# Scheduling of the attention layer's value projection against the first pair's score maxima and query normalisation, with two load-balancing moves to VectorE

A Trainium2 kernel in Tile, reviewed for correctness before it was run.

## The reference

~~~python
import jax, jax.numpy as jnp
from jax import lax
import numpy as np
D_MODEL = 1024
BATCH = 1
SEQ = 512
DEPTH = 2
GRID_W = 64
CTX_LEN = 256
N_MIXERS = 2
N_ATTN_LAYERS = (DEPTH + 1) // 2
N_SSD_LAYERS = DEPTH // 2
EPS = 1e-6
HEAD_DIM = 64
N_HEADS = D_MODEL // HEAD_DIM
N_KV_HEADS = N_HEADS // 4
GQA_GROUP = N_HEADS // N_KV_HEADS
Q_DIM = N_HEADS * HEAD_DIM
KV_DIM = N_KV_HEADS * HEAD_DIM
QKV_DIM = Q_DIM + 2 * KV_DIM
Q_BLOCK = 128
ROPE_THETA = 10000.0
ROPE_AXIS_DIM = HEAD_DIM // 2
D_INNER = 2 * D_MODEL
SSM_HEAD_DIM = 64
N_SSM_HEADS = D_INNER // SSM_HEAD_DIM
N_SSM_GROUPS = 8
HEADS_PER_GROUP = N_SSM_HEADS // N_SSM_GROUPS
D_STATE = 128
D_CONV = 5
CHUNK = 128
GN = N_SSM_GROUPS * D_STATE
CONV_DIM = D_INNER + 2 * GN
SSD_IN_DIM = D_INNER + CONV_DIM + 2 * N_SSM_HEADS
D_FF = 2816
FFN_CONV = 3
kernel_name = "hybrid_gqa_ssd_prefix_dit_block"
def rms_norm(x, g):
    xf = x.astype(jnp.float32)
    y = xf * lax.rsqrt(jnp.mean(xf * xf, axis=-1, keepdims=True) + EPS)
    return (y * g.astype(jnp.float32)).astype(x.dtype)
def modulate(x, shift, scale):
    return x * (1 + scale) + shift
def dwconv_centred(x, w, b):
    k_w = w.shape[0]
    pad = k_w // 2
    length = x.shape[1]
    xp = jnp.pad(x, ((0, 0), (pad, pad), (0, 0)))
    out = b + xp[:, 0:length] * w[0]
    for k in range(1, k_w):
        out = out + xp[:, k:k + length] * w[k]
    return out
def axial_rope_tables(n_tokens):
    rows = n_tokens // GRID_W
    t = jnp.arange(rows * GRID_W)
    row = (t // GRID_W).astype(jnp.float32)
    col = (t % GRID_W).astype(jnp.float32)
    inv = ROPE_THETA ** (-jnp.arange(0, ROPE_AXIS_DIM, 2, dtype=jnp.float32) / ROPE_AXIS_DIM)
    ang = jnp.concatenate([row[:, None] * inv, col[:, None] * inv], axis=-1)
    return jnp.cos(ang), jnp.sin(ang)
def apply_rope(x, cos, sin):
    xr = x.astype(jnp.float32).reshape(*x.shape[:-1], HEAD_DIM // 2, 2)
    x1, x2 = xr[..., 0], xr[..., 1]
    c = cos[None, :, None, :]
    s = sin[None, :, None, :]
    out = jnp.stack([x1 * c - x2 * s, x1 * s + x2 * c], axis=-1)
    return out.reshape(x.shape).astype(x.dtype)
def gqa_attend(q, k, v):
    s = jnp.einsum('bqhgd,bkhd->bhgqk', q, k).astype(jnp.float32) * (HEAD_DIM ** -0.5)
    p = jax.nn.softmax(s, axis=-1).astype(v.dtype)
    return jnp.einsum('bhgqk,bkhd->bqhgd', p, v)
def attention_mixer(h_lat, h_ctx, w_qkv, q_norm, k_norm, w_o, need_ctx_out):
    bsz, seq, _ = h_lat.shape
    l_ctx = h_ctx.shape[1]
    q_l, k_l, v_l = jnp.split(h_lat @ w_qkv, [Q_DIM, Q_DIM + KV_DIM], axis=-1)
    q_l = rms_norm(q_l.reshape(bsz, seq, N_HEADS, HEAD_DIM), q_norm)
    k_l = rms_norm(k_l.reshape(bsz, seq, N_KV_HEADS, HEAD_DIM), k_norm)
    v_l = v_l.reshape(bsz, seq, N_KV_HEADS, HEAD_DIM)
    cos, sin = axial_rope_tables(seq)
    q_l = apply_rope(q_l, cos, sin)
    k_l = apply_rope(k_l, cos, sin)
    if need_ctx_out:
        q_c, k_c, v_c = jnp.split(h_ctx @ w_qkv, [Q_DIM, Q_DIM + KV_DIM], axis=-1)
    else:
        k_c, v_c = jnp.split(h_ctx @ w_qkv[:, Q_DIM:], [KV_DIM], axis=-1)
    k_c = rms_norm(k_c.reshape(bsz, l_ctx, N_KV_HEADS, HEAD_DIM), k_norm)
    v_c = v_c.reshape(bsz, l_ctx, N_KV_HEADS, HEAD_DIM)
    k_all = jnp.concatenate([k_l, k_c], axis=1)
    v_all = jnp.concatenate([v_l, v_c], axis=1)
    n_blk = seq // Q_BLOCK
    qb = q_l.reshape(bsz, n_blk, Q_BLOCK, N_KV_HEADS, GQA_GROUP, HEAD_DIM).transpose(1, 0, 2, 3, 4, 5)
    ob = lax.map(lambda qblk: gqa_attend(qblk, k_all, v_all), qb)
    o_l = ob.transpose(1, 0, 2, 3, 4, 5).reshape(bsz, seq, Q_DIM) @ w_o
    o_c = None
    if need_ctx_out:
        q_c = rms_norm(q_c.reshape(bsz, l_ctx, N_HEADS, HEAD_DIM), q_norm)
        q_c = q_c.reshape(bsz, l_ctx, N_KV_HEADS, GQA_GROUP, HEAD_DIM)
        o_c = gqa_attend(q_c, k_c, v_c).reshape(bsz, l_ctx, Q_DIM) @ w_o
    return o_l, o_c
def ssd_scan(x, dt, a, bm, cm, h0, return_y):
    bsz, length = x.shape[:2]
    nc = length // CHUNK
    xc = x.reshape(bsz, nc, CHUNK, N_SSM_GROUPS, HEADS_PER_GROUP, SSM_HEAD_DIM)
    dtc = dt.reshape(bsz, nc, CHUNK, N_SSM_GROUPS, HEADS_PER_GROUP)
    bc = bm.reshape(bsz, nc, CHUNK, N_SSM_GROUPS, D_STATE)
    cc = cm.reshape(bsz, nc, CHUNK, N_SSM_GROUPS, D_STATE)
    acs = jnp.cumsum(dtc * a, axis=2)
    decay_end = jnp.exp(acs[:, :, -1:] - acs)
    xw = xc * (decay_end * dtc)[..., None]
    states = jnp.einsum('bcsgn,bcsgrp->bcgrpn', bc, xw)
    chunk_decay = jnp.exp(acs[:, :, -1])
    def step(h, inp):
        st, dec = inp
        return h * dec[..., None, None] + st, h
    h_final, h_in = lax.scan(step, h0, (jnp.moveaxis(states, 1, 0), jnp.moveaxis(chunk_decay, 1, 0)))
    if not return_y:
        return None, h_final
    h_in = jnp.moveaxis(h_in, 0, 1)
    seg = acs[:, :, :, None] - acs[:, :, None, :]
    mask = jnp.tril(jnp.ones((CHUNK, CHUNK), dtype=bool))[:, :, None, None]
    decay = jnp.exp(jnp.where(mask, seg, -jnp.inf))
    cb = jnp.einsum('bcqgn,bcsgn->bcqsg', cc, bc)
    w = cb[..., None] * decay * dtc[:, :, None]
    y_diag = jnp.einsum('bcqsgr,bcsgrp->bcqgrp', w, xc)
    y_off = jnp.einsum('bcqgn,bcgrpn->bcqgrp', cc, h_in) * jnp.exp(acs)[..., None]
    y = (y_diag + y_off).reshape(bsz, length, N_SSM_GROUPS, HEADS_PER_GROUP, SSM_HEAD_DIM)
    return y, h_final
def mamba2_mixer(h_lat, h_ctx, w_in, conv_w, conv_b, dt_bias_f, dt_bias_b, a_log_f, a_log_b,
                 d_skip, norm_w, w_out, need_ctx_out):
    a_f = -jnp.exp(a_log_f)
    a_b = -jnp.exp(a_log_b)
    flip = lambda t: jnp.flip(t, axis=1)
    def front(h):
        bsz, length, _ = h.shape
        z, xbc, dt = jnp.split(h @ w_in, [D_INNER, D_INNER + CONV_DIM], axis=-1)
        xbc = jax.nn.silu(dwconv_centred(xbc, conv_w, conv_b))
        xs, bm, cm = jnp.split(xbc, [D_INNER, D_INNER + GN], axis=-1)
        xs = xs.reshape(bsz, length, N_SSM_GROUPS, HEADS_PER_GROUP, SSM_HEAD_DIM)
        bm = bm.reshape(bsz, length, N_SSM_GROUPS, D_STATE)
        cm = cm.reshape(bsz, length, N_SSM_GROUPS, D_STATE)
        dt_f, dt_b = jnp.split(dt, 2, axis=-1)
        dt_f = jax.nn.softplus(dt_f.reshape(bsz, length, N_SSM_GROUPS, HEADS_PER_GROUP) + dt_bias_f)
        dt_b = jax.nn.softplus(dt_b.reshape(bsz, length, N_SSM_GROUPS, HEADS_PER_GROUP) + dt_bias_b)
        return z, xs, bm, cm, dt_f, dt_b
    def bidir(parts, h0f, h0b, return_y):
        z, xs, bm, cm, dt_f, dt_b = parts
        yf, hf = ssd_scan(xs, dt_f, a_f, bm, cm, h0f, return_y)
        yb, hb = ssd_scan(flip(xs), flip(dt_b), a_b, flip(bm), flip(cm), h0b, return_y)
        if not return_y:
            return None, hf, hb
        bsz, length = xs.shape[:2]
        y = yf + flip(yb) + d_skip[..., None] * xs
        y = rms_norm(y.reshape(bsz, length, D_INNER) * jax.nn.silu(z), norm_w) @ w_out
        return y, hf, hb
    parts_c = front(h_ctx)
    h0 = jnp.zeros((h_ctx.shape[0], N_SSM_GROUPS, HEADS_PER_GROUP, SSM_HEAD_DIM, D_STATE), parts_c[1].dtype)
    o_c, hf_c, hb_c = bidir(parts_c, h0, h0, need_ctx_out)
    o_l, _, _ = bidir(front(h_lat), hf_c, hb_c, True)
    return o_l, o_c
def conv_ffn(h, w_up, conv_w, conv_b, w_down):
    g, u = jnp.split(h @ w_up, 2, axis=-1)
    g = dwconv_centred(g, conv_w, conv_b)
    return (jax.nn.silu(g) * u) @ w_down
def setup_inputs(seed: int = 0) -> dict:
    key = jax.random.key(seed)
    ks = jax.random.split(key, 32)
    f32 = jnp.float32
    nrm = lambda k, shape, scale: jax.random.normal(k, shape, f32) * scale
    na, ns = N_ATTN_LAYERS, N_SSD_LAYERS
    G, R = N_SSM_GROUPS, HEADS_PER_GROUP
    dt_init = lambda k: jnp.exp(jax.random.uniform(k, (ns, G, R), f32, np.log(0.001), np.log(0.1)))
    dtf0 = dt_init(ks[14])
    dtb0 = dt_init(ks[15])
    return {
        "x": nrm(ks[0], (BATCH, SEQ, D_MODEL), 1.0),
        "c": nrm(ks[1], (BATCH, D_MODEL), 1.0),
        "ctx": nrm(ks[2], (BATCH, CTX_LEN, D_MODEL), 1.0),
        "c_ctx": nrm(ks[3], (D_MODEL,), 1.0),
        "ada_w": nrm(ks[4], (DEPTH, D_MODEL, 6 * D_MODEL), 0.5 * D_MODEL ** -0.5),
        "ada_b": nrm(ks[5], (DEPTH, 6 * D_MODEL), 0.02),
        "norm_mix_w": 1.0 + nrm(ks[6], (DEPTH, D_MODEL), 0.02),
        "norm_ffn_w": 1.0 + nrm(ks[7], (DEPTH, D_MODEL), 0.02),
        "attn_w_qkv": nrm(ks[8], (na, D_MODEL, QKV_DIM), D_MODEL ** -0.5),
        "attn_q_norm": 1.0 + nrm(ks[9], (na, HEAD_DIM), 0.02),
        "attn_k_norm": 1.0 + nrm(ks[10], (na, HEAD_DIM), 0.02),
        "attn_w_o": nrm(ks[11], (na, Q_DIM, D_MODEL), Q_DIM ** -0.5),
        "ssd_w_in": nrm(ks[12], (ns, D_MODEL, SSD_IN_DIM), D_MODEL ** -0.5),
        "ssd_conv_w": nrm(ks[13], (ns, D_CONV, CONV_DIM), D_CONV ** -0.5),
        "ssd_conv_b": nrm(ks[16], (ns, CONV_DIM), 0.02),
        "ssd_dt_bias_f": dtf0 + jnp.log(-jnp.expm1(-dtf0)),
        "ssd_dt_bias_b": dtb0 + jnp.log(-jnp.expm1(-dtb0)),
        "ssd_a_log_f": jnp.log(jax.random.uniform(ks[17], (ns, G, R), f32, 1.0, 16.0)),
        "ssd_a_log_b": jnp.log(jax.random.uniform(ks[18], (ns, G, R), f32, 1.0, 16.0)),
        "ssd_d": 1.0 + nrm(ks[19], (ns, G, R), 0.02),
        "ssd_norm_w": 1.0 + nrm(ks[20], (ns, D_INNER), 0.02),
        "ssd_w_out": nrm(ks[21], (ns, D_INNER, D_MODEL), D_INNER ** -0.5),
        "ffn_w_up": nrm(ks[22], (DEPTH, D_MODEL, 2 * D_FF), D_MODEL ** -0.5),
        "ffn_conv_w": nrm(ks[23], (DEPTH, FFN_CONV, D_FF), FFN_CONV ** -0.5),
        "ffn_conv_b": nrm(ks[24], (DEPTH, D_FF), 0.02),
        "ffn_w_down": nrm(ks[25], (DEPTH, D_FF, D_MODEL), D_FF ** -0.5),
    }
def reference(x, c, ctx, c_ctx, ada_w, ada_b, norm_mix_w, norm_ffn_w,
              attn_w_qkv, attn_q_norm, attn_k_norm, attn_w_o,
              ssd_w_in, ssd_conv_w, ssd_conv_b, ssd_dt_bias_f, ssd_dt_bias_b,
              ssd_a_log_f, ssd_a_log_b, ssd_d, ssd_norm_w, ssd_w_out,
              ffn_w_up, ffn_conv_w, ffn_conv_b, ffn_w_down):
    silu_c = jax.nn.silu(c)
    silu_cc = jax.nn.silu(c_ctx)
    for i in range(DEPTH):
        need_ctx_out = i < DEPTH - 1
        mod_l = jnp.split((silu_c @ ada_w[i] + ada_b[i])[:, None, :], 6, axis=-1)
        mod_c = jnp.split(silu_cc @ ada_w[i] + ada_b[i], 6, axis=-1)
        h_l = modulate(rms_norm(x, norm_mix_w[i]), mod_l[0], mod_l[1])
        h_c = modulate(rms_norm(ctx, norm_mix_w[i]), mod_c[0], mod_c[1])
        j = i // N_MIXERS
        if i % N_MIXERS == 0:
            o_l, o_c = attention_mixer(h_l, h_c, attn_w_qkv[j], attn_q_norm[j], attn_k_norm[j],
                                       attn_w_o[j], need_ctx_out)
        else:
            o_l, o_c = mamba2_mixer(h_l, h_c, ssd_w_in[j], ssd_conv_w[j], ssd_conv_b[j],
                                    ssd_dt_bias_f[j], ssd_dt_bias_b[j], ssd_a_log_f[j], ssd_a_log_b[j],
                                    ssd_d[j], ssd_norm_w[j], ssd_w_out[j], need_ctx_out)
        x = x + mod_l[2] * o_l
        if need_ctx_out:
            ctx = ctx + mod_c[2] * o_c
        h_l = modulate(rms_norm(x, norm_ffn_w[i]), mod_l[3], mod_l[4])
        x = x + mod_l[5] * conv_ffn(h_l, ffn_w_up[i], ffn_conv_w[i], ffn_conv_b[i], ffn_w_down[i])
        if need_ctx_out:
            h_c = modulate(rms_norm(ctx, norm_ffn_w[i]), mod_c[3], mod_c[4])
            ctx = ctx + mod_c[5] * conv_ffn(h_c, ffn_w_up[i], ffn_conv_w[i], ffn_conv_b[i], ffn_w_down[i])
    return x
_drawn_inputs = setup_inputs
def setup_inputs(seed=0):
    import zlib
    import numpy as np
    out = dict(_drawn_inputs(seed))
    spreads = {}
    factors = {'ctx': 3.517,
     'norm_mix_w': 6.976,
     'norm_ffn_w': 6.346,
     'attn_q_norm': 8.0,
     'attn_k_norm': 8.0,
     'ssd_conv_b': 55.896,
     'ssd_d': 64.0,
     'ssd_norm_w': 64.0,
     'ffn_conv_b': 8.0,
     'ssd_a_log_f': 2.692}
    for name, (base, spread) in spreads.items():
        noise = np.random.default_rng([zlib.crc32(name.encode()), seed]).standard_normal(out[name].shape)
        drawn = base * np.exp(spread * noise) if base else spread * noise
        out[name] = __import__('jax').numpy.asarray(drawn.astype(out[name].dtype))
    for name, factor in factors.items():
        out[name] = (out[name] * factor).astype(out[name].dtype)
    return out
~~~

## The kernel before

This version passed the check below.

Parts that the change does not touch are left out, as marked.

~~~python
from contextlib import ExitStack
import numpy as np
import concourse.bass as bass
from concourse import mybir
P = 128
F32 = mybir.dt.float32
F32R = mybir.dt.float32r
AF = mybir.ActivationFunctionType
ALU = mybir.AluOpType
AX = mybir.AxisListType
PSUM = bass.MemoryType.PSUM
D = 1024
KT = D // P
L = 512
C = 256
T = L + C
HD = 64
NH = 16
NKV = 4
FF = 2816
NFT = FF // P
EPS = 1e-6
PC = {}
# ... lines 24 to 45 left out
NPAR = _n
CST_IDENT, CST_BLK, CST_SEL, CST_COS, CST_SIN = 0, 128, 130, 132, 132 + L
NCST = 132 + 2 * L
class Ctx:
    pass
def t3(g, name, dt=F32, n=T):
    return g.t3p.tile([P, n], dt, tag="t3", bufs=g.n3, name=name)
def t4(g, name, dt=F32):
    return g.p.tile([P, 1024], dt, tag="t4", bufs=10, name=name)
def _r(ap):
    return ap.bitcast(F32)
def split(g, src, hi, lo, lo_engine="dve", pin=False):
    nc = g.nc
    keep = g.tc.keep_in_program_order if pin else lambda i: i
    keep(nc.scalar.copy(hi, src))
    eng = nc.vector if lo_engine == "dve" else nc.gpsimd
    keep(eng.tensor_tensor(lo, src, _r(hi), ALU.subtract))
def load_w(g, dram, lo_engine="dve", pin=False):
    st = t4(g, "wst")
    wh = t4(g, "wh", F32R)
# ... lines 66 to 69 left out
def mm3(g, w, outs, first, last):
    wh, wl = w
    mm = g.nc.tensor.matmul
    for out, (ah, al) in outs:
        mm(out, wh, ah, start=first, stop=False)
# ... lines 75 to 77 left out
def ada(g, src, layer, chunks, m0, nm, big=True):
    nc = g.nc
    cols = nm * len(chunks) * P
    per = (1024 if big else T) // cols
    st = []
    for k0 in range(0, KT, per):
        n = min(per, KT - k0)
        t = t4(g, "wada") if big else t3(g, "wada")
        t = t[:, : n * cols].rearrange("p (k a b) -> p k a b", k=n, a=len(chunks))
        nc.sync.dma_start(t.rearrange("p k a b -> p (k a b)"), src[:, k0 * cols : (k0 + n) * cols])
        st += [t[:, k].rearrange("p a b -> p (a b)") for k in range(n)]
    yield 0
    ps = Bank(g, "ps_ada")
    for k in range(KT):
        j = k % 4
        nc.tensor.matmul(ps[32 * j : 32 * j + 32, 0:cols], g.sc32[:, k, :], st[k], start=k < 4, stop=k >= 4)
    sb = g.t3p.tile([P, 512], F32, tag="t2", bufs=6, name="ada_sb")
    nc.vector.tensor_copy(sb[:, 0:cols], ps[:, 0:cols])
    yield BREAK
    pt = Bank(g, "ps_adt")
    for i in range(cols // P):
        nc.tensor.matmul(pt[:, 2 * i : 2 * i + 2], sb[:, i * P : (i + 1) * P], g.sel, start=True, stop=True)
    for i, ch in enumerate(chunks):
        modulation(g, pt[:, 2 * nm * i : 2 * nm * (i + 1)].rearrange("p (m v) -> p m v", v=2), layer, ch, m0, nm)
# ... lines 102 to 112 left out
def ada_dve(g):
    nc = g.nc
    cb = g.t3p.tile([P, 2 * D], F32, name="cb")
    nc.sync.dma_start(cb, g.I["cflat"].broadcast_to([P, 2 * D]))
    follow(g, nc.scalar.activation(cb, cb, AF.Silu))
    for layer, ch in [(0, 5)] + [(1, c) for c in range(6)]:
        md = g.mod[layer][ch]
        nv = 2 if layer == 0 or ch < 2 else 1
        for m in range(KT):
            w = g.t3p.tile([P, D], F32, tag="wada", bufs=3, name="wada")
            nc.sync.dma_start(w, g.I["adaT"][(ch - 5 if layer == 0 else ch + 1) * KT + m])
            for v in range(nv):
                junk = g.t3p.tile([P, D], F32, tag="junk", bufs=1, name="junk")
                g.tc.keep_in_program_order(nc.vector.scalar_tensor_tensor(
                    junk, w, 1.0, cb[:, v * D : (v + 1) * D], ALU.mult, ALU.mult, accum_out=md[:, m, v : v + 1]))
                if layer == 0 and m == KT - 1 and v == 1 or layer and m == KT - 1 and v == nv - 1:
                    break
                yield
        modulation(g, md[:, :, 0:nv], layer, ch, 0, KT, nv)
        yield
BREAK = object()
class Job:
    def __init__(self, cost, units, prep, ready=lambda: True, ahead=2):
        self.cost, self.units, self.prep, self.ready, self.ahead = cost, units, prep, ready, ahead
        self.began = None
# ... lines 138 to 142 left out
class Weave:
    def __init__(self, steps):
        self.jobs, self.lights, self.now, self.steps, self.left, self.n = [], [], 0, steps, 0.0, 0
    def light(self):
        for it in self.lights:
            if it.at <= self.now and it.ready(self.now):
                self.lights.remove(it)
                it.run()
# ... lines 151 to 153 left out
    def step(self):
# ... lines 155 to 160 left out
        for j in list(self.jobs):
            while self.left > 0 and j.cool <= self.now and not j.prep and j.ready():
                r = next(j.units, None)
                if r is None:
                    j.done = True
                    self.jobs.remove(j)
                    break
                if r is BREAK:
                    j.cool = self.now + 2
                else:
                    self.left -= r
                    j.cost -= r
        self.now += 1
    def drain(self):
        for it in self.lights:
            it.run()
        for j in self.jobs:
            j.start()
            for _ in j.units:
                pass
            j.done = True
class Light:
    def __init__(self, run, at=0, ready=lambda now: True, cost=0.0):
        self.run, self.at, self.ready, self.cost, self.when = run, at, ready, cost, None
def follow(g, bi):
    if g.last_act is not None:
        g.tc.add_manual_dep(bi.ins, g.last_act.ins.name, mybir.DependencyInfo(
            mybir.DependencyClass.NoSync, mybir.DependencyReason.DATA), reason="order of tables")
    g.last_act = bi
def ln_exp(g):
    follow(g, g.nc.scalar.preload_act_table_set("natural_log_exp_and_others"))
def rstd_rows(g, sq, n, cols, width, name, bank):
    nc = g.nc
    c = cols.shape[-1]
    nt = n // P
    ps = bank(f"ss{name}")
    for t in range(nt):
        nc.tensor.matmul(ps[:, t * c : (t + 1) * c], sq[:, t * P : (t + 1) * P], cols, start=True, stop=True)
    small = lambda nm: g.p.tile([P, nt * c], F32, tag="rst", bufs=8, name=nm)
    a, y, u = small("rsa"), small("rsy"), small("rsu")
    nc.vector.tensor_scalar(a, ps[:, : nt * c], 1.0 / width, EPS, ALU.mult, ALU.add)
    for f in ((lambda: nc.scalar.activation(y, a, AF.Ln)), (lambda: nc.scalar.activation(y, y, AF.Exp, scale=-0.5))):
        follow(g, f()) if g.tables else f()
    nc.vector.tensor_tensor(u, y, a, ALU.mult)
    nc.vector.scalar_tensor_tensor(u, y, -0.5, u, ALU.mult, ALU.mult)
    rb = t3(g, f"rb{name}", n=n)
    wide = lambda v: v.unsqueeze(2).broadcast_to([P, nt * c, P // c])
    nc.vector.scalar_tensor_tensor(rb.rearrange("p (a b) -> p a b", b=P // c), wide(u), 1.5, wide(y), ALU.add, ALU.mult)
    yield BREAK
    out = []
    for t0 in range(0, nt, 4):
        pt = bank(f"rsT{name}")
        for t in range(t0, min(nt, t0 + 4)):
            nc.tensor.transpose(pt[:, (t - t0) * P : (t - t0 + 1) * P], rb[:, t * P : (t + 1) * P], g.ident)
        yield (pt, t0 * P, min(n, (t0 + 4) * P))
def parts(x, a=0, b=1 << 30):
    x = x if isinstance(x, list) else [x]
    out, c = [], 0
    for ap in x:
        n = ap.shape[-1]
        lo, hi = max(a, c), min(b, c + n)
        if lo < hi:
            out.append((ap[:, lo - c : hi - c], lo - a, hi - a))
        c += n
    return out
def htiles(g, n, name):
    return tuple(g.p.tile([P, n], F32R, tag=f"h{n}", bufs=16, name=f"{p}{name}") for p in ("hh", "hl"))
def modulated(g, hl, x, rs, a, b, layer, ca, cb, v, m, pool=False):
    nc = g.nc
    n = b - a
    t = t3(g, "ht", n=n)
    for ap, c0, c1 in parts(x[m], a, b):
        nc.vector.scalar_tensor_tensor(t[:, c0:c1], ap, g.moda[layer][ca][:, m, v : v + 1], rs[:, c0:c1],
                                       ALU.mult, ALU.mult)
    bias = g.mod[layer][cb][:, m, v : v + 1]
    hi, lo = (h[:, a:b] for h in hl)
    if pool:
        nc.scalar.activation(t, t, AF.Identity, bias=bias)
        nc.scalar.copy(hi, t)
        nc.gpsimd.tensor_tensor(lo, t, _r(hi), ALU.subtract)
        return
    nc.scalar.activation(hi, t, AF.Identity, bias=bias)
    nc.vector.scalar_tensor_tensor(lo, t, bias, _r(hi), ALU.add, ALU.subtract)
SEGS = {1: [(1, 0, C)], 0: [(0, 0, L // 2), (0, L // 2, L)]}
LAST = SEGS[0][1]
WX = L // 2 + 2
def ending(streams):
    return [s for i in reversed(range(len(streams))) for s in SEGS[i]]
def S(g, name):
    return g.ps.tile([P, 1024], F32, tag="S", bufs=2, name=name)
def Bank(g, name):
    return g.ps.tile([P, 512], F32, tag="B", bufs=4, name=name)
class Norm:
# ... lines 254 to 257 left out
    def scaled(self, x, m):
        g, nc = self.g, self.g.nc
        layer, ca, cb = self.a
        hi, lo = self.early[m] = tuple(g.t3p.tile([P, 512], F32R, tag="t2", bufs=39, name=f"xa{m}")[:, :WX] for _ in range(2))
# ... lines 262 to 264 left out
        nc.scalar.activation(hi[:, :n], ap, AF.Identity, scale=gain)
        nc.vector.scalar_tensor_tensor(lo[:, :n], ap, gain, _r(hi)[:, :n], ALU.mult, ALU.subtract)
        b = g.mod[layer][cb][:, m, 0:1].broadcast_to([P, WX - n])
        nc.scalar.copy(hi[:, n:], b)
        nc.vector.tensor_tensor(lo[:, n:], b, _r(hi)[:, n:], ALU.subtract)
    def sq(self, seg, x, m):
        i, a, b = seg
        nc = self.g.nc
        sq = t3(self.g, f"sq{self.name}", n=b - a)
        for ap, c0, c1 in parts(x[i][m], a, b):
            nc.scalar.activation(sq[:, c0:c1], ap, AF.Square)
        if m in (0, 6):
            self.acc[seg, m] = sq
            return
        acc = self.acc[seg, 6 if m == 7 else 0]
        (nc.vector if m == 7 else nc.gpsimd).tensor_tensor(acc, acc, sq, ALU.add)
        if m == 7:
            nc.vector.tensor_tensor(acc, acc, self.acc[seg, 0], ALU.add)
    def gen(self, seg, x, lag=2):
        i, a, b = seg
        g, nc, n = self.g, self.g.nc, b - a
        for _ in range(lag):
            yield
        rows = rstd_rows(g, self.acc[seg, 6], n, g.ones[:, :1], D, self.name, lambda nm: Bank(g, nm))
        next(rows)
        for _ in range(lag):
            yield
        rs = t3(g, f"rs{self.name}", n=n)
        nc.scalar.copy(rs, next(rows)[0][:, :n])
        for m in range(KT):
            modulated(g, self.h[i][m], x[i], rs, a, b, *self.a, self.streams[i][1], m, pool=m % 2)
            yield
    def chain(self, seg, lag=2):
        i, a, b = seg
        g, n = self.g, b - a
        for _ in range(lag):
            yield
        rows = rstd_rows(g, self.acc[seg, 6], n, g.ones[:, :1], D, self.name, lambda nm: Bank(g, nm))
        next(rows)
        for _ in range(lag):
            yield
        self.rs[seg] = t3(g, f"rs{self.name}", n=n)
        g.nc.scalar.copy(self.rs[seg], next(rows)[0][:, :n])
    def rows(self, seg, x):
        i, a, b = seg
# ... lines 310 to 331 left out
def late_first(g, ws, norm, x):
# ... lines 333 to 338 left out
    for i, (c0, h) in enumerate(runs):
        last = i == len(runs) - 1
        n = 0
        for ps, w in tiles:
# ... lines 343 to 350 left out
            if last:
                for _ in chain:
                    pass
                v, b = ps[:, 2 * half : 3 * half], g.p.tile([P, 2], F32, tag="rst", bufs=8, name="wb")
# ... lines 355 to 361 left out
def attention(g, adas, project, X):
    nc, I = g.nc, g.I
    S64 = slice(0, 64), slice(64, 128)
    Bk, Sb = (lambda name: Bank(g, name)), (lambda name: S(g, name))
    t2 = lambda name, dt=F32: g.t3p.tile([P, 512], dt, tag="t2", bufs=6, name=name)
    g.h = [[htiles(g, n, f"a{i}_{m}") for m in range(KT)] for i, n in enumerate((L, C))]
    hl, hc = g.h
    ET = mybir.EngineType
# ... lines 370 to 375 left out
    def slab_tile(name):
        if not spare:
            return t3(g, name, F32R)
        tag, bufs, n = spare.pop(0)
        return g.t3p.tile([P, n], F32R, tag=tag, bufs=bufs, name=name)[:, :W6]
    def slab():
        k = len(slabs)
        slabs.append(None)
        st = t4(g, "wst")[:, :W6]
        nc.sync.dma_start(st, I["wslab"][k])
        yield
        slabs[k] = hi, lo = slab_tile("wsh"), slab_tile("wsl")
        split(g, st, hi, lo, lo_engine="pool" if k < 7 else "dve")
    loads = [slab() for _ in range(KT)]
    xs = [[X[:, m, c0:c1] for m in range(KT)] for c0, c1 in ((0, L), (L, T))]
    next(mods[0])
    next(loads[0])
# ... lines 393 to 400 left out
    for _ in range(24):
        nc.tensor.matmul(warm[:, :P], g.ones, g.ones, start=True, stop=True)
    acc = t3(g, "acc", n=L)
    for m in range(KT):
        sq = t2("sql") if m else acc
        nc.scalar.activation(sq, xs[0][m], AF.Square)
        if m:
            nc.vector.tensor_tensor(acc, acc, sq, ALU.add)
    norm = rstd_rows(g, acc, L, g.ones[:, :1], D, "a", Bk)
    g.qn8 = g.const.tile([P, 1], F32, name="qn8")
    nc.vector.tensor_scalar(g.qn8, g.par[:, PC["qn"] : PC["qn"] + 1], -0.5 / HD * HD ** -0.5, None, ALU.mult)
    kn = g.const.tile([P, 1], F32, name="kn")
    nc.vector.tensor_scalar(kn, g.par[:, PC["kn"] : PC["kn"] + 1], -0.5 / HD, None, ALU.mult)
    e = g.p.tile([P, 2 * KT], F32, name="silu")
    nc.scalar.activation(e, g.cin, AF.Exp, scale=-1.0)
# ... lines 416 to 425 left out
    rs_ps, rsl = rsl, t3(g, "rsl", n=L)
    nc.scalar.copy(rsl, rs_ps)
    pl = [Sb("ps_l") for _ in range(2)]
    pl = [pl[j // 2][:, (j % 2) * 512 : (j % 2) * 512 + 512] for j in range(4)] + [Bk("ps_l"), Bk("ps_l")]
# ... lines 430 to 432 left out
    for m in range(KT):
# ... lines 434 to 438 left out
        if m in (1, 2):
            for a in range(4 * m - 4, 4 * m):
                sq = t2("sqc")[:, :C] if a else sqc
                nc.scalar.activation(sq, xs[1][a], AF.Square)
                if a:
                    nc.vector.tensor_tensor(sqc, sqc, sq, ALU.add)
        if m == 3:
            norm = rstd_rows(g, sqc, C, g.ones[:, :1], D, "a", Bk)
            next(norm)
        if m == 4:
            rsc = t3(g, "rsc", n=C)
            pt, _, _ = next(norm)
            nc.scalar.copy(rsc, pt[:, :C])
        for j in range(6):
            if m + 1 < KT and j == 0:
                next(mods[m + 1])
            k_step(m, j, pl[j], hl)
            if m + 1 < KT:
                if j == 0:
                    next(loads[m + 1], None)
                if j == 0 + 1:
                    next(mods[m + 1])
                    modulated(g, hl[m + 1], xs[0], rsl, 0, L, 0, 1, 0, 0, m + 1)
            if m >= 4 and j == 1:
                for a in (2 * m - 8, 2 * m - 7):
                    modulated(g, hc[a], xs[1], rsc, 0, C, 0, 1, 0, 1, a, pool=True)
    for _ in mods:
        next(_, None)
    man.__exit__(None, None, None)
    nc.sync.dma_start(g.cs, I["cst"][:, CST_COS:])
    raw = [t3(g, f"raw{j}") for j in range(6)]
    for j in range(6):
        nc.scalar.copy(raw[j][:, :L], pl[j])
    wv = []
    vt = [g.t3p.tile([P, NKV * HD], F32, name=f"v{t}") for t in range(T // P)]
    def values():
        for t in range(T // P):
            h, c0 = (hl, t * P) if t < 4 else (hc, t * P - L)
            ps = Bk("ps_v")
            for k in range(KT):
                w = tuple(w[:, (k % 4) * 256 : (k % 4 + 1) * 256] for w in wv[k // 4])
                ah, al = (a[:, c0 : c0 + P] for a in h[k])
                for i, (s, mv) in enumerate(((ah, w[0]), (ah, w[1]), (al, w[0]))):
                    nc.tensor.matmul(ps[:, :256], s, mv, start=k == 0 and i == 0, stop=k == KT - 1 and i == 2)
                yield 0.32
            nc.scalar.copy(vt[t], ps[:, :256])
    eps64 = g.const.tile([P, 1], F32, name="eps64")
    nc.vector.memset(eps64, EPS)
    def normed(qs, gain):
        sq = t3(g, "qsq")
        nc.scalar.activation(sq, qs, AF.Square)
        nc.scalar.activation(qs, qs, AF.Identity, scale=gain)
        sw = t2("qsw")
        for b in range(4):
            nc.sync.dma_start(sw[32 * (b ^ 1) : 32 * (b ^ 1) + 32], qs[32 * b : 32 * b + 32, :L])
        ss = []
        for c0, c1 in ((0, L), (L, T)):
            ps = Bk("ssq")
            for s in S64:
                nc.tensor.matmul(ps[s, : c1 - c0], g.ones[s, :HD], sq[s, c0:c1], start=True, stop=True)
            ss.append((ps[:, : c1 - c0], slice(c0, c1)))
        nc.vector.tensor_tensor(qs[:, :L], qs[:, :L], g.cos, ALU.mult)
        nc.vector.tensor_tensor(sw, sw, g.sin, ALU.mult)
        nc.vector.tensor_tensor(qs[:, :L], qs[:, :L], sw, ALU.add)
        yield
        y, u = t3(g, "qy"), sq
        for ps, c in ss:
            nc.scalar.activation(y[:, c], ps, AF.Ln, scale=1.0 / HD, bias=eps64)
        nc.scalar.activation(y, y, AF.Exp, scale=-0.5)
        nc.scalar.activation(u, y, AF.Square)
        for ps, c in ss:
            nc.vector.scalar_tensor_tensor(u[:, c], ps, HD * EPS, u[:, c], ALU.add, ALU.mult)
        nc.vector.tensor_tensor(qs, qs, y, ALU.mult)
        nc.vector.scalar_tensor_tensor(qs, u, -3.0 * HD, qs, ALU.add, ALU.mult)
        yield
    k2 = {}
    def keys(j, qs):
        yield from normed(qs, kn)
        for e in range(2):
            h, l = t3(g, f"kh{j}{e}", F32R), t3(g, f"kl{j}{e}", F32R)
            s, o = S64[e], S64[1 - e]
            nc.scalar.copy(h[s], qs[s])
            nc.scalar.copy(h[o], qs[s])
            nc.vector.tensor_tensor(l[s], qs[s], _r(h)[s], ALU.subtract)
            nc.scalar.copy(l[o], _r(l)[s])
            k2[2 * j + e] = (h, l)
    qprep = {}
    def queries(p, qs):
        yield from normed(qs(), g.qn8)
        qprep[p] = t3(g, "qh", F32R), t3(g, "ql", F32R)
        split(g, qs(), *qprep[p])
    qraw, wq = {}, {}
    def wq_load(p):
        wq[p] = t4(g, "wst")
        nc.sync.dma_start(wq[p], I["wq"][p - 4])
    def wq_split(p):
        wh, wl = t4(g, "wh", F32R), t4(g, "wl", F32R)
        split(g, wq[p], wh, wl)
        wq[p] = (wh, wl)
    def q_units(p):
        qraw[p] = qs = t3(g, "qs")
        for h, c0, n in ((hc, L, C), (hl, 0, L)):
            ps = Bk("ps_q")
            for k in range(KT):
                ks = slice(k * P, (k + 1) * P)
                mm3(g, (wq[p][0][:, ks], wq[p][1][:, ks]), [(ps[:, :n], h[k])], k == 0, k == KT - 1)
                yield 3 * n / 2400 + 0.04
            nc.scalar.copy(qs[:, c0 : c0 + n], ps[:, :n])
    onesr = g.const.tile([P, P], F32R, name="onesr")
    nc.scalar.copy(onesr, g.ones)
    id2 = g.const.tile([P, HD], F32, name="id2")
    for h in S64:
        nc.gpsimd.tensor_copy(id2[h], g.ident[h, h])
    small = lambda name, dt=F32: g.p.tile([P, 2, T // P], dt, tag="mx", bufs=4, name=name)
    class Pair:
        def __init__(self, p):
            self.p, self.kv = p, p // 2
            self.todo = []
        def maxima(self):
            qh, kh = qprep[self.p][0], k2[self.kv][0]
            lat, ctx, mz = small("ma"), small("mb"), small("mz")
            def scores(ts, k0, n, out):
                ps = Sb("ps_m")
                for i, t in enumerate(ts):
                    for e in range(2):
                        nc.tensor.matmul(ps[:, 512 * e + n * i : 512 * e + n * i + n], qh[S64[e], t * P : (t + 1) * P],
                                         kh[S64[e], k0 : k0 + n], start=True, stop=True)
                nc.vector.reduce_max(out[:, :, ts[0] : ts[-1] + 1], ps.rearrange("p (e t k) -> p e t k", e=2, k=n),
                                     axis=AX.X, negate=True)
            scores((4, 5), L, C, lat)
            nc.vector.tensor_copy(ctx[:, :, 4:], lat[:, :, 4:])
            yield
            for t in (0, 2):
                scores((t,), 0, L, lat)
                yield
                scores((t + 1,), 0, L, lat)
                yield
                scores((t, t + 1), L, C, ctx)
                if t:
                    for e in range(2):
                        for h in range(2):
                            nc.vector.tensor_tensor(mz.rearrange("p h t -> p t h")[S64[e], :, h], lat[S64[h], e],
                                                    ctx[S64[h], e], ALU.min)
                    self.diag = g.t3p.tile([P, T], F32R, tag="mrow", bufs=2, name=f"diag{self.p}")
                    v = self.diag.rearrange("p (t h q) -> p t h q", h=2, q=64)
                    for h in range(2):
                        nc.vector.tensor_tensor(v[:, :, h], id2.unsqueeze(1).broadcast_to([P, T // P, 64]),
                                                mz[:, h].unsqueeze(2).broadcast_to([P, T // P, 64]), ALU.mult)
                yield
        def steps(self):
            (qh, ql), (kh, kl) = qprep[self.p], k2[self.kv]
            po = acc = None
            o = g.t3p.tile([P, T], F32, tag="o", bufs=2, name=f"o{self.p}")
            def values(po, pr, t, off, n, first, last):
                v = vt[t][:, self.kv * HD : (self.kv + 1) * HD]
                for e in range(2):
                    nc.tensor.matmul(po[S64[e], :n], v, pr[:, 512 * e + off : 512 * e + off + n], start=first, stop=last)
            def final(po, ps, acc, out):
                n = out.shape[-1]
                for e in range(2):
                    nc.tensor.matmul(ps[S64[e], :n], g.ones[:, :HD], acc[:, n * e : n * e + n], start=True, stop=True)
                y, u = t2("y")[:, :n], t2("u")[:, :n]
                nc.scalar.activation(y, ps, AF.Ln)
# ... lines 602 to 609 left out
            def later_ctx(pr, acc):
# ... lines 611 to 614 left out
                if self.p < 6:
                    nc.sync.dma_start(odram[self.p], o)
            prev = None
            for t in range(7):
                ps, pr = Sb("ps_s"), g.t3p.tile([P, 1024], F32, tag="pr", bufs=3, name="pr")
                for q0, n, k0, off in (((0, L, t * P, 0),) if t < 6 else ((L, C, L, 0), (L, C, L + P, C))):
                    q, k = slice(q0, q0 + n), slice(k0, k0 + P)
                    outs = [ps[:, 512 * e + off : 512 * e + off + n] for e in range(2)]
                    for i, (a, b) in enumerate(((kh, qh), (kl, qh), (kh, ql))):
                        for e in range(2):
                            nc.tensor.matmul(outs[e], a[S64[e], k], b[S64[e], q], start=i == 0, stop=False)
                    for e in range(2):
                        nc.tensor.matmul(outs[e], onesr[S64[e]], self.diag[S64[e], q], start=False, stop=True)
                nc.scalar.activation(pr, ps, AF.Exp)
                if t == 0:
                    po = Bk("ps_o")
                elif t == 1:
                    acc = g.t3p.tile([P, 1024], F32, tag="acc", bufs=1, name="acc")
                    nc.vector.tensor_tensor(acc, prev, pr, ALU.add)
                elif t < 6:
                    nc.vector.tensor_tensor(acc, acc, pr, ALU.add)
                else:
                    acc = t2("accc")
                    halves = pr.rearrange("p (e k q) -> p e k q", e=2, k=2)
                    nc.vector.tensor_tensor(acc.rearrange("p (e q) -> p e q", e=2), halves[:, :, 0], halves[:, :, 1], ALU.add)
                prev = pr
                yield (lambda t=t, pr=pr, po=po, acc=acc: later_lat(po, pr, t, acc)) if t < 6 else (
                    lambda pr=pr, acc=acc: later_ctx(pr, acc))
            g.o.append(o)
    early = []
    for n, j in enumerate((0, 1, 2, 4, 5, 3)):
        ps = Bk("ps_c")
        for k in range(KT):
            k_step(k, j, ps[:, :C], hc)
        nc.scalar.copy(raw[j][:, L:], ps[:, :C])
        if n in (1, 3):
            wv.append(load_w(g, I["wv"][len(wv)], lo_engine="pool", pin=True))
        if n in (1, 2):
            early.append(keys(0, raw[0]) if n == 1 else queries(0, lambda: raw[1]))
        for gen in early:
            next(gen, None)
    vals = values()
    for gen in early:
        for _ in gen:
            next(vals)
            next(vals)
    for p, j in ((1, 2), (2, 4), (3, 5)):
        qraw[p] = raw[j]
    chain = {p: queries(p, lambda p=p: qraw[p]) for p in range(1, 8)}
    chain["k"] = keys(1, raw[3])
    g.oT = {}
    odram = [g.dp.tile([P, T], F32, name=f"odram{p}") for p in range(6)]
    od = {}
    def oload(p):
        od[p] = t3(g, f"od{p}")
        nc.sync.dma_start(od[p], odram[p])
    def osplit(p):
        hl_, hc_ = htiles(g, L, f"ol{p}"), htiles(g, C, f"oc{p}")
# ... lines 673 to 677 left out
    pairs = [Pair(p) for p in range(NH // 2)]
    weave = Weave(7 * len(pairs))
    jobs = {}
    def ada_job(gen):
# ... lines 682 to 699 left out
    for fs in ((0, 1), (2, 3, 4)):
        jobs[fs] = Job(8 * len(fs) * 1.05, project(fs, wo), None,
                       lambda fs=fs: all(f in g.oT and isinstance(wo.get(f), tuple) for f in fs))
    a = [ada_job(gen) for gen in adas]
    weave.jobs = [jobs[4], a[0], jobs[5], a[1], jobs[6], a[2], jobs[7], a[3], a[4], a[5], jobs[0, 1], jobs[2, 3, 4]]
    def chained(key, at, ready=lambda: True):
        gen, its = chain[key], []
        for i in range(3):
            its.append(Light(lambda: next(gen, None), at, cost=0.0 if i else 1.45,
                             ready=(lambda now: ready()) if i == 0 else
                             (lambda now, b=its[i - 1], d=3 - i: b.when is not None and now >= b.when + d)))
        return its
    def loaded(load, spl, at, ready=lambda now: True):
        first = Light(load, at - 3, ready)
        return first, Light(spl, at, lambda now: first.when is not None and now >= first.when + 2)
    wsplit = lambda p: Light(lambda: wq_split(p), 0, lambda now: jobs[p].began is not None and now >= jobs[p].began + 2)
    q2, q3, kk = chained(2, 0), chained(3, 5), chained("k", 13)
    qc = {p: chained(p, at, lambda p=p: jobs[p].done) for p, at in ((4, 9), (5, 20), (6, 29), (7, 36))}
    lw = {f: loaded(lambda f=f: wo_load(f), lambda f=f: wo_split(f), at) for f, at in ((0, 25), (1, 27), (2, 35), (3, 37), (4, 39))}
    lo = {f: loaded(lambda f=f: oload(f), lambda f=f: osplit(f), at, lambda now, f=f: jobs[7].done and len(g.o) > f and now >= 7 * f + 9)
          for f, at in ((0, 31), (1, 31), (2, 36), (3, 38), (4, 40), (5, 46))}
    free = [x[0] for f in range(6) for x in (lw.get(f), lo[f]) if x]
    weave.lights = [q2[0], wsplit(5), q2[1], q2[2], q3[0], wsplit(6), q3[1], q3[2], wsplit(7), *qc[4], *kk, *qc[5],
                    lw[0][1], lw[1][1], lo[0][1], lo[1][1], *qc[6], lw[2][1], lo[2][1], lw[3][1], lo[3][1], *qc[7],
                    lw[4][1], lo[4][1], lo[5][1]]
    qfirst = chain[1]
    jobs[4].start()
    m = pairs[0].maxima()
    for i, _ in enumerate(vals):
        if i % 5 == 0:
            next(m, None)
        if i % 6 == 5:
            next(qfirst, None)
        if i == 20:
            wq_split(4)
    for _ in m:
        pass
    for _ in qfirst:
        pass
    late_step = None
    for p in range(NH // 2):
        m = iter(())
        if p < 7:
            for it in [it for it in weave.lights if it in {2: q2, 3: q3}.get(p + 1, qc.get(p + 1, [])) + (kk if p == 3 else [])]:
                it.run()
                weave.lights.remove(it)
            m = pairs[p + 1].maxima()
        for t, todo in enumerate(pairs[p].steps()):
            next(m, None)
            if late_step:
                late_step()
            late_step = todo
            for it in list(free):
                if it.at <= weave.now and it.ready(weave.now):
                    it.run()
                    it.when = weave.now
                    free.remove(it)
            weave.step()
            if p == 7 and t == 3:
                osplit(6)
    late_step()
    assert not weave.lights, len(weave.lights)
    weave.drain()
    osplit(7)
def down(g, ws, acts, gate, streams, x, order, norm=None, ms=range(KT), side=iter(())):
    nc = g.nc
    bg = iter(())
    for group in order:
        for m in ms:
            cols = slice(m * P, (m + 1) * P)
            ps = [(i, a, b, Bank(g, f"ps_d{i}")[:, : b - a]) for i, a, b in group]
            for i, a, b, o in ps:
                for k, (wh, wl) in enumerate(ws):
                    mm3(g, (wh[:, cols], wl[:, cols]), [(o, tuple(t[:, a:b] for t in acts[k][i]))],
                        k == 0, k == len(ws) - 1)
            for i, a, b, o in ps:
                for ap, c0, c1 in parts(x[i][m], a, b):
                    v = streams[i][1]
                    nc.vector.scalar_tensor_tensor(ap, o[:, c0:c1], gate[:, m, v : v + 1], ap, ALU.mult, ALU.add)
                if norm:
                    norm.sq((i, a, b), x, m)
            next(bg, None)
            next(side, None)
# ... lines 783 to 787 left out
def ffn(g, layer, streams, x, h, first, nxt=None, side=iter(()), after=()):
    nc, I = g.nc, g.I
    ns = len(streams)
    tot = sum(n for n, _ in streams)
    off = [0, L]
# ... lines 793 to 795 left out
    def gemm(t):
# ... lines 797 to 800 left out
        else:
            w = load_w(g, I["wup"][layer, t])
            if t % NFT == 1:
                out = []
                for i in range(ns):
                    ps = Bank(g, "ps_up1")
                    for _ in gemm_in(g, [(ps, w)], h, (0, 0), [[s] for s in whole[0] if s[0] == i]):
                        pass
                    out.append((ps, [i]))
                return [(ps[:, : streams[i][0]], off[i], off[i] + streams[i][0], i) for ps, (i,) in out]
            ps = S(g, "ps_up")
            for _ in gemm_in(g, [(ps, w)], h, off, [[s] for s in whole[0]]):
                pass
        return [(ps[:, :tot], 0, tot, None)]
    def place(f):
        for _ in range(2 if f < 4 else 1):
            next(side, None)
    def up(f):
# ... lines 819 to 828 left out
        follow(g, nc.scalar.activation(cv, cv, AF.Silu))
        place(f)
        pu = gemm(NFT + f)
        place(f)
        hd = t3(g, "hd", n=tot)
        for ps, a, b, _ in pu:
# ... lines 835 to 840 left out
    for n in [3] + [2] * 8 + [3] if nxt else [2] * 11:
        segs.append(range(f, f + n))
        f += n
    acts, pend, wf = {}, None, []
    def flush(fs, order, norm=None, after=None):
        ws = [load_w(g, I["wdown"][layer, f * P : (f + 1) * P]) for f in fs]
        if after:
            wf.extend(firsts(g, *after))
# ... lines 849 to 860 left out
def ssd(g, x, norm, wf, bg, close):
# ... lines 862 to 866 left out
    pool = lambda n, **k: ph.enter_context(tc.tile_pool(name=n, bufs=1, **k))
    dp = pool("dram", space=bass.MemoryType.DRAM)
    xd = dp.tile([D, L], F32, name="xd")
# ... lines 870 to 873 left out
    TW = L + 2 + C
    t3 = lambda g, nm, dt=F32: g.t3p.tile([P, TW], dt, tag="t3", bufs=g.n3, name=nm)
    t2 = lambda nm, dt=F32, n=512: g.t3p.tile([P, n], dt, tag="t2", bufs=39, name=nm)
    small = lambda nm, shape: g.t3p.tile(shape, F32, name=nm)
# ... lines 878 to 888 left out
    TH = T // 2
# ... lines 890 to 915 left out
    ad, ead = dp.tile([H2, L], F32, name="ad"), dp.tile([H2, L], F32, name="ead")
# ... lines 917 to 925 left out
    def conv(ps, j, both, cv):
# ... lines 927 to 933 left out
        for tap in (0, 1, 3, 4):
            i = nc.vector.scalar_tensor_tensor(cv, raw[:, tap : tap + n], par(f"sw{tap}", j), cv, ALU.mult, ALU.add)
            while late:
                g.tc.add_manual_dep(i.ins, late.pop().ins.name, mybir.DependencyInfo(
# ... lines 938 to 942 left out
    def inproj(gi):
        G = Group()
# ... lines 945 to 965 left out
    def core(gi, G):
        xt = g.t3p.tile([P, nt, 256], F32, tag="xt", bufs=1, name="xt")
# ... lines 968 to 1015 left out
        W = []
        for r in range(4):
            hd = 4 * gi + r
            E = []
# ... lines 1020 to 1122 left out
    xn = [[g.p.tile([P, C], F32, tag="h256", bufs=16, name=f"x{m}{i}") for i in range(2)] for m in range(KT)]
# ... lines 1124 to 1206 left out
def body(nc, tc, I, out, dbg=None):
# ... lines 1208 to 1211 left out
    pool = lambda n, st=es, **k: st.enter_context(tc.tile_pool(name=n, bufs=1, **k))
# ... lines 1213 to 1215 left out
    X = pool("x", phx).tile([P, KT, T], F32, name="X")
# ... lines 1217 to 1219 left out
    cst = g.cst = g.const.tile([P, CST_COS], F32, name="cst")
    g.cs = g.t3p.tile([P, 2 * L], F32, name="cs")
    g.cos, g.sin = g.cs[:, :L], g.cs[:, L:]
    g.par = g.const.tile([P, NPAR], F32, name="par")
# ... lines 1224 to 1228 left out
    g.ones = g.const.tile([P, P], F32, name="ones")
    nc.vector.memset(g.ones, 1.0)
    g.sc32 = g.const.tile([P, KT, 32], F32, name="sc32")
# ... lines 1232 to 1234 left out
    g.mod = [[g.const.tile([P, KT, 2], F32, name=f"mod{i}{c}") for c in range(6)] for i in range(2)]
    g.moda = [{c: g.const.tile([P, KT, 2], F32, name=f"moda{i}{c}") for c in (1, 4)} for i in range(2)]
# ... lines 1237 to 1278 left out
def host(inputs):
# ... lines 1280 to 1301 left out
    for nm, key in (("alog", "ssd_a_log"), ("dtb", "ssd_dt_bias")):
        par[:, PC[nm]] = np.tile(np.concatenate([f[key + "_f"][0].reshape(-1), f[key + "_b"][0].reshape(-1)]), 2)
# ... lines 1304 to 1310 left out
    par[:, PC["qn"]] = np.tile(f["attn_q_norm"][0][perm], 2)
    par[:, PC["kn"]] = np.tile(f["attn_k_norm"][0][perm], 2)
# ... lines 1313 to 1328 left out
    cst[:, CST_COS : CST_COS + L] = np.tile(cos, (4, 1))
# ... lines 1330 to 1348 left out
def kernel(**inputs):
# ... lines 1350 to 1354 left out
    aps = {
        k[3:]: nc.dram_tensor(k, a.shape, mybir.dt.from_np(a.dtype), kind="ExternalInput").ap()
        for k, a in arrays.items()
    }
    out = nc.dram_tensor("out_dram", (D, L), F32, kind="ExternalOutput").ap()
# ... lines 1360 to 1364 left out
~~~

## The change

The value projection should run on TensorE with the first pair's maxima and the second pair's query normalisation placed between its products at chosen points. A helper, `ordered`, adds same-engine order edges from those products to the latest value product, recorded in `placed`, and the loop over `vals` starts the side work later and at a different pace. VectorE also takes over the low half of the `wv` split from GpSimd, and it writes the second copy of the keys' low part directly instead of leaving a copy to ScalarE.

~~~diff
--- before.py
+++ after.py
@@ -186,8 +186,12 @@
     if g.last_act is not None:
         g.tc.add_manual_dep(bi.ins, g.last_act.ins.name, mybir.DependencyInfo(
             mybir.DependencyClass.NoSync, mybir.DependencyReason.DATA), reason="order of tables")
     g.last_act = bi
+def ordered(g, bi, prev):
+    if prev is not None:
+        g.tc.add_manual_dep(bi.ins, prev.ins.name, mybir.DependencyInfo(
+            mybir.DependencyClass.NoSync, mybir.DependencyReason.DATA), reason="place among products")
 def ln_exp(g):
     follow(g, g.nc.scalar.preload_act_table_set("natural_log_exp_and_others"))
 def rstd_rows(g, sq, n, cols, width, name, bank):
     nc = g.nc
@@ -470,17 +474,18 @@
     for j in range(6):
         nc.scalar.copy(raw[j][:, :L], pl[j])
     wv = []
     vt = [g.t3p.tile([P, NKV * HD], F32, name=f"v{t}") for t in range(T // P)]
+    placed = [None]
     def values():
         for t in range(T // P):
             h, c0 = (hl, t * P) if t < 4 else (hc, t * P - L)
             ps = Bk("ps_v")
             for k in range(KT):
                 w = tuple(w[:, (k % 4) * 256 : (k % 4 + 1) * 256] for w in wv[k // 4])
                 ah, al = (a[:, c0 : c0 + P] for a in h[k])
                 for i, (s, mv) in enumerate(((ah, w[0]), (ah, w[1]), (al, w[0]))):
-                    nc.tensor.matmul(ps[:, :256], s, mv, start=k == 0 and i == 0, stop=k == KT - 1 and i == 2)
+                    placed[0] = nc.tensor.matmul(ps[:, :256], s, mv, start=k == 0 and i == 0, stop=k == KT - 1 and i == 2)
                 yield 0.32
             nc.scalar.copy(vt[t], ps[:, :256])
     eps64 = g.const.tile([P, 1], F32, name="eps64")
     nc.vector.memset(eps64, EPS)
@@ -494,9 +499,9 @@
         ss = []
         for c0, c1 in ((0, L), (L, T)):
             ps = Bk("ssq")
             for s in S64:
-                nc.tensor.matmul(ps[s, : c1 - c0], g.ones[s, :HD], sq[s, c0:c1], start=True, stop=True)
+                ordered(g, nc.tensor.matmul(ps[s, : c1 - c0], g.ones[s, :HD], sq[s, c0:c1], start=True, stop=True), placed[0])
             ss.append((ps[:, : c1 - c0], slice(c0, c1)))
         nc.vector.tensor_tensor(qs[:, :L], qs[:, :L], g.cos, ALU.mult)
         nc.vector.tensor_tensor(sw, sw, g.sin, ALU.mult)
         nc.vector.tensor_tensor(qs[:, :L], qs[:, :L], sw, ALU.add)
@@ -518,10 +523,10 @@
             h, l = t3(g, f"kh{j}{e}", F32R), t3(g, f"kl{j}{e}", F32R)
             s, o = S64[e], S64[1 - e]
             nc.scalar.copy(h[s], qs[s])
             nc.scalar.copy(h[o], qs[s])
-            nc.vector.tensor_tensor(l[s], qs[s], _r(h)[s], ALU.subtract)
-            nc.scalar.copy(l[o], _r(l)[s])
+            for to in (s, o):
+                nc.vector.tensor_tensor(l[to], qs[s], _r(h)[s], ALU.subtract)
             k2[2 * j + e] = (h, l)
     qprep = {}
     def queries(p, qs):
         yield from normed(qs(), g.qn8)
@@ -560,10 +565,12 @@
             def scores(ts, k0, n, out):
                 ps = Sb("ps_m")
                 for i, t in enumerate(ts):
                     for e in range(2):
-                        nc.tensor.matmul(ps[:, 512 * e + n * i : 512 * e + n * i + n], qh[S64[e], t * P : (t + 1) * P],
-                                         kh[S64[e], k0 : k0 + n], start=True, stop=True)
+                        o = nc.tensor.matmul(ps[:, 512 * e + n * i : 512 * e + n * i + n], qh[S64[e], t * P : (t + 1) * P],
+                                             kh[S64[e], k0 : k0 + n], start=True, stop=True)
+                        if self.p == 0:
+                            ordered(g, o, placed[0])
                 nc.vector.reduce_max(out[:, :, ts[0] : ts[-1] + 1], ps.rearrange("p (e t k) -> p e t k", e=2, k=n),
                                      axis=AX.X, negate=True)
             scores((4, 5), L, C, lat)
             nc.vector.tensor_copy(ctx[:, :, 4:], lat[:, :, 4:])
@@ -647,9 +654,9 @@
         for k in range(KT):
             k_step(k, j, ps[:, :C], hc)
         nc.scalar.copy(raw[j][:, L:], ps[:, :C])
         if n in (1, 3):
-            wv.append(load_w(g, I["wv"][len(wv)], lo_engine="pool", pin=True))
+            wv.append(load_w(g, I["wv"][len(wv)], pin=True))
         if n in (1, 2):
             early.append(keys(0, raw[0]) if n == 1 else queries(0, lambda: raw[1]))
         for gen in early:
             next(gen, None)
@@ -725,11 +732,11 @@
     qfirst = chain[1]
     jobs[4].start()
     m = pairs[0].maxima()
     for i, _ in enumerate(vals):
-        if i % 5 == 0:
+        if i >= 19 and i % 3 == 1:
             next(m, None)
-        if i % 6 == 5:
+        if i >= 20 and i % 7 == 6:
             next(qfirst, None)
         if i == 20:
             wq_split(4)
     for _ in m:
~~~

## The check

The check is the build for the chip, then a run in the instruction-level simulator with its race detector on. The run must end, and the outputs must be finite and agree with the reference within bounds. The ways it can end:

A. it passes
B. a data race: two accesses to the same memory (SBUF, PSUM or DRAM) that nothing orders, a PSUM bank conflict among them
C. a semaphore race: a wait that different increments can meet, or an increment or clear that is not ordered with a wait and can change what the wait sees
D. deadlock or hang: instructions wait on each other for ever, whether the build finds the cycle, the simulator stops, or the run times out
E. NaN or inf turns up in an output or on the way
F. wrong values: finite, but they differ from the reference by more than the check allows
G. a read of memory that was never written or still holds another tile's data, or an access out of bounds
H. the build refuses the kernel: no space, an operand or instruction that the hardware rules do not allow, or a check of the builder such as low-precision accumulation
I. the chip stops the program with an error

## The review, before the run

**Order edges.** `ordered` uses the same call and argument order as the existing `follow`, so the newer product waits on the older one.
- `placed[0]` is set only by value products already emitted, so every edge points backwards in the program and none can close a cycle.
- Both ends are on TensorE, so a NoSync edge is enough.
- During the early `keys(0, ...)` and `queries(0, ...)`, `placed[0]` is None and the helper does nothing.
- The methods of `Pair` reach `placed` as a closure of `attention`. The local `o` in `scores` shadows nothing used there.

During the loop the recorded value product writes a `ps_v` bank that is still open, because its `nc.scalar.copy(vt[t], ...)` comes only on a later resume. In program order, an `ssq` tile therefore cannot hold the same bank during the loop. After the loop the bank is freed through that copy, which itself waits on the product. The maxima use tag "S", not "B".

**Trip counts.** `values` yields 6 × 8 = 48 times. The early generators finish by n = 4, so the loop sees i = 0..47.
- `maxima` has 7 yields and needs 8 resumes. `i >= 19 and i % 3 == 1` gives 19, 22, ..., 46, which is ten, so it ends at i = 40.
- `queries(1)` needs 3 resumes. `i >= 20 and i % 7 == 6` gives 20, 27, 34, 41, so it ends at 34.
- The draining loops `for _ in m` and `for _ in qfirst` remain. `qprep[1]` and `diag` exist before `pairs[0].steps()` and `pairs[1].maxima()`.

**Slots, in program order.**
- Tag "B", 4 slots: two `ssq` live from i = 20 to 27, plus one `ps_v`. At i = 24 the copy of t = 2 precedes the first write of t = 3, so the peak is 3.
- Tag "S", 2 slots: one `ps_m` per step, reduced at once. The `ps_l` tiles were copied out earlier.
- Tag "t3": neither `maxima` nor `values` writes one, so the sequence of first writes is unchanged.
- Tag "t4", 10 slots: `wq_split(4)` stays at i = 20. Four `wv` halves plus three `wq` tiles make seven from these loads, as before.
- "mx" (3 of 4) and "mrow" are unchanged.

With backward edges, first writes in order per tag and a free slot at each first write in program order, the earliest unissued instruction can always go.

**Key low part.** `tensor_tensor(l[to], qs[s], _r(h)[s], ...)` with `to = o` writes 64 partitions across the halves. The passing code already does that on VectorE in the `mz` minimum, from `lat[S64[h]]` to `S64[e]`. Both inputs start at the same partition, so the hang that the Trainium skill's "VectorE: DVE Perf Modes" describes for inputs in different quadrants does not arise. The value is the same subtraction with the same F32R output, so `l[o]` equals the old copy. The extra reads of `qs` and `h` are ordinary tracked accesses.

**Split of `wv`.** `load_w(..., pin=True)` now pins a VectorE subtract. `ada_dve` already passes VectorE instructions to `keep_in_program_order`. The subtract waits on its ScalarE copy and on the DMA, both earlier. VectorE may stall there, but nothing those wait on comes later.

**PSUM flags.** Each `ssq` bank gets two `start=True` products on partitions 0–63 and 64–127. The "PSUM" page of the Trainium skill clears bits per bank and quadrant, so they stay independent, and this is unchanged. No accumulation group shares both a bank and a quadrant with another open one.

**Numerics.** No formula changes, and no new tile is left unwritten.

**Least trusted place.** The unseen behaviour of `keep_in_program_order` on VectorE inside `attention`, together with the new TensorE edges, could stall the schedule in a way that program-order reasoning misses. A second doubt is whether `nc.tensor.matmul` returns an object with `.ins`, as the ScalarE calls do.

Chances: A 0.88, B 0.02, C 0.01, D 0.04, E 0.005, F 0.015, G 0.01, H 0.015, I 0.005.

Forecast: A

## The result

The version passed the check. It also gave the right result on a Trainium2 chip.

## Which parts matter

Each of these was run through the same check:

- the change without its part at lines 482 to 498 (from `nc.tensor.matmul(ps[:, :256], s, mv, start=k == 0 and i == 0, stop=k =`) of the kernel before: passed the check
- the change without its part at lines 564 to 565 (from `nc.tensor.matmul(ps[:, 512 * e + n * i : 512 * e + n * i + n], qh[S64[`) of the kernel before: passed the check

## Why

**Order edges.** `placed[0]` is assigned only when `values()` emits a product. `ordered(g, ..., placed[0])` is called on a product emitted later, so the waiter always stands after the product it waits for. Both are on TensorE, and no cycle can arise from these edges alone. For `keys(0, ...)` and `queries(0, ...)` no value product exists yet, `placed[0]` is None, and the helper does nothing.

The runs settle that the edges are not needed to pass. Without the part at lines 482 to 498, nothing is ever recorded, so the remaining calls in `scores` are empty, and that version passed. Without the part at lines 564 to 565, only the maxima lose their edges, and that passed too. Correctness therefore rests on Tile's own tracked dependencies, and the edges only choose a place. An edge to a product that stands later in the code, and that itself waits on the first, would have closed a cycle; this was not run.

**Pacing of the side work.** The early generators finish inside the six-pass context loop, so all 48 yields of `values()` remain for `enumerate(vals)`.
- `if i >= 19 and i % 3 == 1` fires ten times. `maxima` needs eight resumes and ends at i = 40.
- `if i >= 20 and i % 7 == 6` fires at 20, 27, 34 and 41. `chain[1]` needs three resumes and ends at 34.
- The loops `for _ in m` and `for _ in qfirst` still follow, so a slower pace would only leave more work to them.

Without enough resumes and without those loops, `qprep[1]` or `diag` would be missing when the pair steps begin. That would be a Python error at build time; it was not run.

**PSUM banks.** The two `ssq` tiles are written in the resume at i = 20 and last read by instructions emitted at i = 27. Beside them stands one `ps_v`, since `nc.scalar.copy(vt[t], ps[:, :256])` comes before the next `Bk("ps_v")`. That makes three of the four slots of tag "B" for these users. The maxima use tag "S", and `nc.vector.reduce_max` reads each `ps_m` in the same step that writes it.

**Keys.** `nc.vector.tensor_tensor(l[to], qs[s], _r(h)[s], ALU.subtract)` keeps both inputs on half `s` and moves only the output. Both halves of `l` receive the same difference, which the old version obtained by copying `_r(l)[s]`. VectorE writing across halves was already used in the `mz` minimum. Had the inputs followed `to` as `qs[to]`, the second half would subtract `h` from the other head's keys and give a wrong low part; this was not run. `h[o]` is still a copy of `qs[s]`, so the high and low parts agree in both halves.

**The `wv` split.** `load_w(g, I["wv"][len(wv)], pin=True)` takes the default `lo_engine="dve"`. The pinned subtract waits on its ScalarE copy, which stands before it in `split`, and on whatever fills the `src` that both read. The copy is earlier in code order, so keeping program order agrees with that wait; what `keep_in_program_order` does beyond its name is not shown.

**Not settled.** The key change, the `wv` move and the new pacing were not run apart; they are known good only as parts of the whole. Whether the edges improve the time is not shown. Lines left out, such as the rest of `load_w` and the body of `Job.start`, were not read.

## On a chip

The simulator's pass alone may leave open whether VectorE hangs when an instruction whose two SBUF inputs start in different quadrants is followed by certain later VectorE instructions, a rule the Trainium skill's "VectorE: DVE Perf Modes" gives as a model of the hardware. The new key subtract keeps both inputs on the same start partition by its code, and the result states that this version gave right values on a Trainium2 chip. Whether the new order is faster there rests on nothing shown.

## The review in hindsight

The forecast was right. The step that decided it was "every edge points backwards in the program and none can close a cycle", together with the count of resumes: eight for `maxima` ending at i = 40 and three for the query chain ending at i = 34. The pass of the full version bears out the first; since the draining loops remain, it does not test the counts. The two runs with parts left out show a different thing, that the edges are not needed: the first of them passes with no edges recorded at all.

For the hang, the check of the key subtract looked at the inputs' start partitions, which in the skill's model decide whether an instruction is one that a later one can hang behind, and it found an existing use of the same cross-half write in `mz`.

The two doubts named at the end, the pinned VectorE subtract and the `.ins` of a TensorE product, were both answered by the check passing. The result shows no flaw in the steps.

## What to carry to other kernels

When a change adds same-engine order edges, check that each one points from a later instruction to an earlier one in the code, and that the kernel is still right with the edges removed; here both versions with edges left out passed. When side work is re-paced inside a loop, count the generator's resumes against the trips that fire, and check that a draining loop follows. When an engine takes over a copy across partitions, check that both SBUF inputs of the VectorE instruction still start in the same quadrant.
